# A change to a kernel

A Trainium2 kernel in raw Bass. Each change is traced through the code before it is run; then its result is given, and at the end why.

## The inputs

From the reference program:

~~~python
D_MODEL = 2048
BATCH = 1
SEQ = 256
DEPTH = 1
SB_HEADS = 8
SB_HEAD_DIM = 128
SB_WIDTH = SB_HEADS * SB_HEAD_DIM
MLA_HEADS = 8
MLA_NOPE_DIM = 128
MLA_ROPE_DIM = 64
MLA_V_DIM = 128
MLA_Q_RANK = 512
MLA_KV_RANK = 256
MLA_WIDTH = MLA_HEADS * MLA_V_DIM
MLA_QK_DIM = MLA_NOPE_DIM + MLA_ROPE_DIM
MIX_WIDTH = SB_WIDTH + MLA_WIDTH
ROPE_THETA = 10000.0
Q_BLOCK = 128
IN_PROJ_WIDTH = 3 * SB_WIDTH + MLA_Q_RANK + MLA_KV_RANK + MLA_ROPE_DIM
IN_SPLITS = [SB_WIDTH, 2 * SB_WIDTH, 3 * SB_WIDTH, 3 * SB_WIDTH + MLA_Q_RANK,
             3 * SB_WIDTH + MLA_Q_RANK + MLA_KV_RANK]
PEER_HEADS = 8
PEER_N_KEYS = 128
PEER_N_EXPERTS = PEER_N_KEYS * PEER_N_KEYS
PEER_QUERY_DIM = 256
PEER_HALF = PEER_QUERY_DIM // 2
PEER_TOPK = 16
PEER_CHUNK = 128
NORM_EPS = 1e-6
kernel_name = "hymba_sba_mla_peer_adaln_block"
_drawn_inputs = setup_inputs
def setup_inputs(seed: int = 0) -> dict:
    key = jax.random.key(seed)
    ks = jax.random.split(key, 24)
    f32 = jnp.float32
    D = D_MODEL
    def nrm(k, shape, scale):
        return jax.random.normal(k, shape, f32) * scale
    def gain(k, shape):
        return 1.0 + 0.02 * jax.random.normal(k, shape, f32)
    offset = jax.random.randint(ks[2], (BATCH, 1), 0, 1024, dtype=jnp.int32)
    positions = (offset + jnp.arange(SEQ, dtype=jnp.int32)[None, :]).astype(jnp.int32)
    return {
        "x": nrm(ks[0], (BATCH, SEQ, D), 1.0),
        "c": nrm(ks[1], (BATCH, D), 1.0),
        "positions": positions,
        "w_ada": nrm(ks[3], (DEPTH, D, 6 * D), D ** -0.5),
        "b_ada": nrm(ks[4], (DEPTH, 6 * D), 0.02),
        "norm1_g": gain(ks[5], (DEPTH, D)),
        "w_in": nrm(ks[6], (DEPTH, D, IN_PROJ_WIDTH), D ** -0.5),
        "mla_q_norm_g": gain(ks[7], (DEPTH, MLA_Q_RANK)),
        "w_uq": nrm(ks[8], (DEPTH, MLA_Q_RANK, MLA_HEADS * MLA_QK_DIM), MLA_Q_RANK ** -0.5),
        "mla_kv_norm_g": gain(ks[9], (DEPTH, MLA_KV_RANK)),
        "w_ukv": nrm(ks[10], (DEPTH, MLA_KV_RANK, MLA_HEADS * (MLA_NOPE_DIM + MLA_V_DIM)), MLA_KV_RANK ** -0.5),
        "out_norm_sba_g": gain(ks[11], (DEPTH, SB_WIDTH)),
        "out_norm_mla_g": gain(ks[12], (DEPTH, MLA_WIDTH)),
        "w_o": nrm(ks[13], (DEPTH, MIX_WIDTH, D), MIX_WIDTH ** -0.5),
        "norm2_g": gain(ks[14], (DEPTH, D)),
        "w_peer_q": nrm(ks[15], (DEPTH, D, PEER_HEADS * PEER_QUERY_DIM), D ** -0.5),
        "peer_keys1": nrm(ks[16], (DEPTH, PEER_HEADS, PEER_N_KEYS, PEER_HALF), PEER_HALF ** -0.5),
        "peer_keys2": nrm(ks[17], (DEPTH, PEER_HEADS, PEER_N_KEYS, PEER_HALF), PEER_HALF ** -0.5),
        "peer_u": nrm(ks[18], (DEPTH, PEER_N_EXPERTS, D), D ** -0.5),
        "peer_v": nrm(ks[19], (DEPTH, PEER_N_EXPERTS, D), PEER_HEADS ** -0.5),
        "final_norm_g": gain(ks[20], (D,)),
    }
def setup_inputs(seed=0):
    import zlib
    import numpy as np
    out = dict(_drawn_inputs(seed))
    spreads = {}
    factors = {'norm1_g': 3.943,
     'mla_q_norm_g': 8.0,
     'mla_kv_norm_g': 4.349,
     'out_norm_sba_g': 14.246,
     'out_norm_mla_g': 14.623,
     'norm2_g': 10.403,
     'final_norm_g': 8.47}
    for name, (base, spread) in spreads.items():
        noise = np.random.default_rng([zlib.crc32(name.encode()), seed]).standard_normal(out[name].shape)
        drawn = base * np.exp(spread * noise) if base else spread * noise
        out[name] = __import__('jax').numpy.asarray(drawn.astype(out[name].dtype))
    for name, factor in factors.items():
        out[name] = (out[name] * factor).astype(out[name].dtype)
    return out
~~~

## The kernel

This version passes the check below. Parts that the changes do not touch are left out, as marked.

~~~python
import math
from contextlib import ExitStack
import numpy as np
import concourse.bass as bass
from concourse import mybir
ALU = mybir.AluOpType
ACT = mybir.ActivationFunctionType
AX = mybir.AxisListType
F32 = mybir.dt.float32
F32R = mybir.dt.float32r
I32 = mybir.dt.int32
U32 = mybir.dt.uint32
P = 128
D = 2048
KC = D // P
T = 256
TT = T // P
H = 8
QR, KVR, ROPE, HALF = 512, 256, 64, 32
NK = 128
TOPK = 16
SB_SCALE = 128 ** -0.5
MLA_SCALE = 192 ** -0.5
EPS = 1e-6
NEG = -1e30
NTILES = NK
SLOTS = TT * H * TOPK
QJOBS = TT * H
QUAD = 32
QUADS = P // QUAD
GROUPS = TOPK // QUADS
KB = 1024
# ... lines 33 to 39 stand in the diff
BATCH = 8
BATCHES = P // BATCH
def build(nc, x, c, positions, w_ada, b_ada, norm1_g, w_in, mla_q_norm_g, w_uq, mla_kv_norm_g,
          w_ukv, out_norm_sba_g, out_norm_mla_g, w_o, norm2_g, w_peer_q, peer_keys1, peer_keys2,
          peer_u, peer_v, final_norm_g, dense_u, dense_v, out):
    ctx = ExitStack()
    nc_sem = lambda name: ctx.enter_context(nc.semaphore(name))
    BASE = 16512
    A, B, C, E = BASE, BASE + 128 * KB, BASE + 172 * KB, BASE + 196 * KB
    def at(name, offset, shape, dtype=F32):
        return nc.alloc_sbuf_tensor_at(name, shape, dtype, offset=offset)
    e_next = [E]
    def small(name, shape, dtype=F32):
        size = 4 * int(np.prod(shape[1:]))
        t = at(name, e_next[0], shape, dtype)
        e_next[0] += (size + 31) // 32 * 32
        return t
    ring = [at(f"ring{s}", A + 32 * KB * s, [P, 32 * KB // 4]) for s in range(2)]
    xs = at("xs", A + 96 * KB, [P, TT, D])
    sbq = at("sbq", A + 96 * KB, [P, H, T])
    sbk = at("sbk", A + 104 * KB, [P, H, T])
    x2 = at("x2", A + 96 * KB, [P, TT, D])
    s_all = at("s_all", B, [P, TT, 2 * H, NK])
    hT = at("hT", B, [P, KC, T])
    hT_low = at("hT_low", B, [P, KC, T], F32R)
    hT_high = at("hT_high", A + 112 * KB, [P, KC, T], F32R)
    win_high = [at(f"win_high{b}", o, [P, 1024], F32R)
                for b, o in enumerate((B + 16 * KB, B + 20 * KB, C + 8 * KB, C + 12 * KB))]
    ada_first = [at(f"ada_first{b}", o, [P, 2, 512]) for b, o in enumerate(
        [B + 24 * KB, B + 28 * KB, C, C + 4 * KB, C + 16 * KB, C + 20 * KB] + [A + (32 + 4 * k) * KB for k in range(8)])]
    first_acc = [at(f"first_acc{b}", o, [P, 2, 512]) for b, o in enumerate((A + 124 * KB, B + 32 * KB))]
    opened = [[at(f"opened{k}_{b}", A + (64 + 24 * b + 8 * k) * KB, [P, 2048]) for k in range(3)] for b in range(2)]
    ada_late = [at(f"ada_late{b}", A + (64 + 8 * b) * KB, [P, D]) for b in range(3)]
    ada_last = [at(f"ada_last{b}", o, [P, D]) for b, o in enumerate((B + 16 * KB, B + 24 * KB, C + 16 * KB))]
    ada_acc = at("ada_acc", A + 88 * KB, [P, D])
    mix = at("mix", A + 112 * KB, [P, 2 * H, T])
    h2T = at("h2T", A + 112 * KB, [P, KC, T])
    qnT = at("qnT", B, [P, H, T])
    knT = at("knT", B + 8 * KB, [P, H, T])
    vm = at("vm", B + 16 * KB, [P, TT, H * P])
    sbv = at("sbv", B + 24 * KB, [P, TT, H * P])
    qpeT = at("qpeT", B + 32 * KB, [P, H // 2, T])
    kpeT = at("kpeT", B + 36 * KB, [P, 2, T])
    tri = at("tri", B + 38 * KB, [P, P])
    mask_sb = at("mask_sb", B + 38 * KB + 512, [P, P])
    mask_mla = at("mask_mla", B + 39 * KB, [P, 3 * P])
    trig = at("trig", B + 40 * KB + 512, [P, 8, TT * HALF])
    lat = at("lat", C, [P, TT, QR + KVR + ROPE])
    cqT = at("cqT", C + 7 * KB, [P, QR // P, T])
    ckvT = at("ckvT", C + 11 * KB, [P, KVR // P, T])
    qpe = at("qpe", C + 13 * KB, [P, TT, H * ROPE])
    kpad = at("kpad", C + 17 * KB, [P, 2, TT, P])
    vrow = at("vrow", B + 36 * KB, [P, 2, P])
    junk = at("junk", B + 24 * KB, [P, QR])
    za = [at(f"za{k}", C + 4608 * k, [P, 3, 384]) for k in range(2)]
    ma = [at(f"ma{k}", C + 9216 + 3072 * k, [P, 2, 384]) for k in range(2)]
    sq = at("sq", C + 9216 + 6144, [P, 2, T])
    xs2 = at("xs2", C, [P, TT, D])
    g1b = at("g1b", C + 16 * KB, [P, D])
    knat = at("knat", B, [P, 2, H, P])
    ring_low = [at(f"ring_low{s}", A + 32 * KB * s, [P, 32 * KB // 4], F32R) for s in range(2)]
    mix_high_part = at("mix_high_part", C, [P, 2 * H, T], F32R)
    mix_low_part = at("mix_low_part", A + 112 * KB, [P, 2 * H, T], F32R)
    wo_high = [at(f"wo_high{b}", B + (8 + 4 * b) * KB, [P, 1024], F32R) for b in range(4)]
    tmpo = at("tmpo", B + 40 * KB, [P, 2, 512])
    junk2 = at("junk2", B + 24 * KB, [P, 512])
    kT = at("kT", B + 32 * KB, [P, 2 * H, P])
    pq = at("pq", B + 40 * KB, [P, 2, 2, T])
    h2 = at("h2", C, [P, TT, D])
    g2b = at("g2b", A + 112 * KB, [P, D])
    fgb = [at(f"fgb{b}", o, [P, D // 2]) for b, o in enumerate((B + 4 * KB, B + 40 * KB))]
    v_rows = [at(f"v_rows{b}", A + (16 + 8 * b) * KB, [P, D]) for b in range(6)]
    u_rows = [at(f"u_rows{b}", A + (64 + 8 * b) * KB, [P, D]) for b in range(4)]
    dense_rows = [at(f"dense_rows{b}", o, [P, D]) for b, o in enumerate(
# ... lines 114 to 123 stand in the diff
    ones = small("ones", [P, P])
    iota16 = small("iota16", [P, TOPK])
    vcA = small("vcA", [P, P])
    vcB = small("vcB", [P, 54])
    modc = small("modc", [P, 96])
    cact = small("cact", [P, KC])
    a1c = small("a1c", [P, KC])
    a2c = small("a2c", [P, KC])
    posi = small("posi", [P, TT], I32)
    st = small("st", [P, 16])
    mxd = small("mxd", [P, 2, 8])
    rs_g = small("rs_g", [P, 2 * TT])
    expert = small("expert", [P, TT * H, TOPK], U32)
    gate = small("gate", [P, QJOBS, TOPK])
    gate_sum = small("gate_sum", [P, TT * H])
    hidden = small("hidden", [P, 4, TOPK])
    hidden_half = small("hidden_half", [P, 4, TOPK])
    kept = small("kept", [P, 2, TOPK])
    sparse = small("sparse", [P, TOPK], U32)
    halves = small("halves", [P, TT, 2, H, TOPK])
    iota128 = small("iota128", [P, NK])
    rt = at("rt", e_next[0], [P, 2, H * HALF])
    ident32 = small("ident32", [P, QUAD])
    expert_rows = small("expert_rows", [P, QJOBS, GROUPS, QUADS], U32)
    weight_rows = small("weight_rows", [P, 2, GROUPS, QUADS])
    tk_v = small("tk_v", [P, 3, TOPK])
    tk_i = small("tk_i", [P, 3, TOPK], U32)
    tk_ab = small("tk_ab", [P, 2, TOPK], U32)
    tk_f = small("tk_f", [P, 2, TOPK])
    tk_at = small("tk_at", [P, 2, TOPK])
    diag = [small(f"diag{b}", [P, QUAD]) for b in range(TOPK)]
    assert e_next[0] <= 229368, e_next[0]
    ps = nc.alloc_psum_tensor("ps", [P, 8, 512], F32)
    cand = ps[:, 4, :].rearrange("p (k n) -> p k n", k=2)
    oh = ps[:, 5, :].rearrange("p (s r) -> p s r", r=TOPK)
    rest = ps[:, 5, 0:NK]
    filled = [nc_sem(f"bank{b}_filled") for b in range(8)]
    emptied = [nc_sem(f"bank{b}_emptied") for b in range(8)]
    unit, used = {}, [0] * 8
    def plan(names, banks):
        for k, name in enumerate(names):
            b = banks[k % len(banks)]
            unit[name] = (b, used[b])
            used[b] += 1
    def take(pe, name):
        b, o = unit[name]
        if o:
            pe.wait_ge(emptied[b], o)
        return ps[:, b, :]
    def fill(ins, name):
        ins.then_inc(filled[unit[name][0]], 1)
    def full(eng, name):
        b, o = unit[name]
        eng.wait_ge(filled[b], o + 1)
        return ps[:, b, :]
    def empty(ins, name):
        ins.then_inc(emptied[unit[name][0]], 1)
    def copied(eng, name):
# ... lines 182 to 194 left out
    ring_loaded = [[nc_sem(f"ring{s}_{half}_half_loaded") for half in ("first", "second")] for s in range(2)]
# ... lines 196 to 247 left out
    def ada_sums(lo, hi):
        for k in range(lo, hi):
# ... lines 250 to 257 left out
    def ada_finish(part):
        nc.vector.wait_ge(ada_columns, part - 1)
        lo, hi = KC * part, KC * part + KC
        nc.vector.tensor_tensor(modc[:, lo:hi], ps[:, 7, lo:hi], vcA[:, 32 + lo:32 + hi],
# ... lines 262 to 288 left out
    plan([f"{name}_{i}" for name, _, _ in IN_ITEMS for i in range(2)], [0, 1, 2, 3, 4, 5])
    plan(["cqT0", "cqT1", "ckvT", "kpeT"] + [f"uq{u}" for u in range(4)] + ["qpe0", "qpe1"]
         + [f"kn{u}" for u in range(4)] + [f"vm{u}" for u in range(4)] + ["qpeT0", "qpeT1"], [4, 5, 0, 1, 2, 3])
    for n, (name, _, _) in enumerate(IN_ITEMS[3:]):
# ... lines 293 to 301 left out
    plan([f"w{n}_{g}_{t}" for n in range(4) for g in range(2) for t in range(TT) if n or g]
# ... lines 303 to 307 left out
    plan([f"S{i}" for i in range(DENSE)] , [6, 7])
    plan([f"g2b{g}" for g in range(4)] + [f"fg{g}" for g in range(4)], [4, 5])
    for t in range(TT):
        plan([f"slots{t}"], [6])
        plan([f"dw{t}_{b}" for b in range(BATCHES)], [7, 6])
# ... lines 313 to 330 left out
    class Pair:
# ... lines 332 to 340 left out
        def of(self, part, k, lo=0, n=None):
            return part[:, k, lo:self.width if n is None else lo + n]
# ... lines 343 to 358 left out
    opened_loaded = [[nc_sem(f"opened{k}_{b}_loaded") for b in range(2)] for k in range(len(OPENING))]
# ... lines 360 to 379 left out
        return ps[:, 7 - j % 2, :]
    def summed_columns(j):
        nc.tensor.wait_ge(first_steps, KC * (j + 1))
        for s in range(2):
            for b in range(4):
                o = KC * s + 4 * j + b
                ins = nc.tensor.matmul(first_bank(j)[:, o:o + 1], first_acc[j % 2][:, s, P * b:P * b + P], ones[:, 0:1],
                                       start=(s == 0 and b == 0), stop=True, skip_group_check=True)
        ins.then_inc(first_columns, 1)
    def opened_read_through(eng, j, k):
        if j == 3:
            full(eng, f"{OPENING[k]}_1")
        else:
            eng.wait_ge(opened_read, len(OPENING) * j + k + 1)
    WIDTH = {name: width for name, _, width in IN_ITEMS}
    COL = {name: col for name, col, _ in IN_ITEMS}
    ADA_IN, ADA_OUT = 71, 86
    ada_after = {c: (37 + (c - 4) * 11 // 18, 37 + (c - 3) * 11 // 18) for c in range(4, 22)}
    ada_after.update({c: (48 + (c - 25) * 11 // 15, 48 + (c - 24) * 11 // 15) for c in range(25, 40)})
    JOBS = 2 * H
    neg_abs, log_term, decay_ready, log_weight, weight_exp, weights_ready = map(
        nc_sem, ("neg_abs", "log_term", "decay_ready", "log_weight", "weight_exp", "weights_ready"))
    row_max, row_exp, probs_ready, squares_ready, squares_summed, x2_loaded = map(
        nc_sem, ("row_max", "row_exp", "probs_ready", "squares_ready", "squares_summed", "x2_loaded"))
    SCALED, DECAY, WEIGHT = 0, 1, 2
    PROB, PROBT = 0, 1
    def diagonals(ap):
        return ap.rearrange("p (b n) -> p b n", n=P)[:, 0:3:2, :]
    def steps(k, *stages):
        return [(s, k - lag) for lag, s in stages if 0 <= k - lag < JOBS]
    grp_norm, x2_mixed, x2_part, x2_squared, x2_norm, xs2_act, xs2_vec = map(
        nc_sem, ("grp_norm", "x2_mixed", "x2_part", "x2_squared", "x2_norm", "xs2_act", "xs2_vec"))
    mix_high, mix_low = nc_sem("mix_high"), nc_sem("mix_low")
    a2_ready, keys_loaded = map(nc_sem, ("a2_ready", "keys_loaded"))
    def h2_evict(eng, u):
        bank = full(eng, f"h2T{u}")
        for k in range(2):
            ch = 2 * u + k
            if eng is nc.scalar:
                ins = nc.scalar.activation(h2T[:, ch, :], bank[:, T * k:T * k + T], ACT.Identity,
                                           bias=modc[:, SH2 + ch:SH2 + ch + 1], scale=a2c[:, ch:ch + 1])
            else:
                ins = nc.vector.tensor_scalar(h2T[:, ch, :], bank[:, T * k:T * k + T], a2c[:, ch:ch + 1],
                                              modc[:, SH2 + ch:SH2 + ch + 1], ALU.mult, ALU.add)
        empty(ins, f"h2T{u}")
    u_landed = [nc_sem(f"u_rows{b}_landed") for b in range(len(u_rows))]
    v_landed = [nc_sem(f"v_rows{b}_landed") for b in range(len(v_rows))]
    dense_landed = [nc_sem(f"dense_rows{b}_landed") for b in range(2)]
    first_dense_landed = nc_sem("first_dense_rows_landed")
    spare_landed = [nc_sem(f"spare_rows{b}_landed") for b in range(len(spare_rows))]
    tail_landed = nc_sem("tail_rows_landed")
    groups_used = nc_sem("v_row_groups_used")
    experts_ready, experts_spread, shifted, exponents, gates_ready, dots, activated, weighted, weights_spread, diagonal, summed, ident32_ready, halves_joined = map(
        nc_sem, ("experts_ready", "experts_spread", "shifted", "exponents", "gates_ready", "dots", "activated", "weighted",
                 "weights_spread", "diagonal", "summed", "ident32_ready", "halves_joined"))
    one_hots, row_hots, dense_used, dense_summed, dense_taken, dense_added = map(
        nc_sem, ("one_hots", "row_hots", "dense_used", "dense_summed", "dense_taken", "dense_added"))
    y_taken, y_added, y_squared, y_var, y_std, y_rstd, y_done, out_stored = map(
        nc_sem, ("y_taken", "y_added", "y_squared", "y_var", "y_std", "y_rstd", "y_done", "out_stored"))
# ... lines 439 to 450 stand in the diff
        return max(QUADS * g + LAG, min(QUADS * g + LEAD, between))
    def gather_key(n):
        if n < 2:
            return 24
        if n < len(v_rows):
            return 31
        if n >= LAST:
            return SLOTS
        if TAIL <= n < TAIL + 6:
            return TAIL_FREE + (n - TAIL) // 4
        ahead = AHEAD[(n >= SPARE[0][0]) + (n >= SPARE[0][1])]
        key = max(TAIL_FREE if n >= TAIL else 0, group_order(n // QUADS) + n % QUADS - ahead)
        return max(key, group_order(row_before[n] // QUADS) + 4) if row_before[n] is not None else key
    def diagonal_key(g):
        q, m = divmod(g, GROUPS)
        if q == QJOBS - 1:
            return QUADS * g + 8
        return max(26 if q == 0 else TOPK * (q + 1) + 5 + m, group_order(g - GROUPS) + 2 if g >= GROUPS else 0)
    def group_key(g):
        return max(group_order(g), diagonal_key(g))
    def tile_key(i):
        return 22 + 2 * i
# ... lines 473 to 479 stand in the diff
        return (i for i in range(count) if key(i) == n)
    row_places = list(zip(v_rows + spare_rows, v_landed + spare_landed))
    row_slots = [[] for _ in row_places]
    row_home, row_before = {}, {}
    for n in list(range(TAIL)) + list(range(TAIL + 4, LAST)):
        if TAIL + 4 <= n < TAIL + 6:
            b = len(v_rows) + n - TAIL - 4
        else:
            open_now = list(range(len(v_rows))) + [len(v_rows) + k for k, (first, end) in enumerate(SPARE) if first <= n < end]
            b = min(open_now, key=lambda b: row_slots[b][-1] if row_slots[b] else -1)
        row_home[n], row_before[n] = (b, len(row_slots[b])), row_slots[b][-1] if row_slots[b] else None
        row_slots[b].append(n)
    def last_before_tail(b):
        return [n for n in row_slots[b] if n < TAIL][-1]
    def v_slot(n):
        if n >= LAST:
            b = n - LAST
            return u_rows[b], u_landed[b], 16 * (SLOTS // len(u_rows) + 1)
        if TAIL <= n < TAIL + 4:
            return tail_rows[n - TAIL], tail_landed, 64
        b, use = row_home[n]
        return (*row_places[b], 16 * (use + 1))
    def group_used(eng, g):
        eng.wait_ge(groups_used, g + 1)
# ... lines 504 to 510 stand in the diff
        b, use = (s - 3) % 2, (s - 3) // 2
        return dense_rows[b], dense_landed[b], use
    def dense_rows_used(eng, s):
        if s < DENSE:
            full(eng, f"S{s}")
        else:
            eng.wait_ge(dense_used, s - DENSE + 1)
    def dense_arrived(s):
        rows, landed, use = dense_place(s)
        nc.tensor.wait_ge(landed, 16 * (use + 1))
        return rows
    with nc.Block() as block:
        @block.sync
        def _(sp):
            for k, vecs in enumerate((VA, VB)):
                for v, r, n in vecs:
                    sp.dma_start(vrow[r:r + n, k, :], v[0].rearrange("(r q) -> r q", q=P)).then_inc(vec_loaded, 16)
            for i in range(4):
                first_load(sp, i)
            sp.dma_start(xs[:, :, :], x_view).then_inc(x_loaded, 16)
            for i in range(4, KC):
                first_load(sp, i)
            def open_item(k, name, j):
                w = opened[j % 2][k][:, :].rearrange("p (kc n) -> p kc n", kc=4)
                if j == 1 and k == 0:
                    full(sp, "xT7")
                if j >= 2:
                    opened_read_through(sp, j - 2, k)
                sp.dma_start(w[:, :, 0:WIDTH[name]], win_view[:, 4 * j:4 * j + 4, COL[name]:COL[name] + WIDTH[name]])\
                    .then_inc(opened_loaded[k][j % 2], 16)
            for j in range(4):
                for k, name in enumerate(OPENING):
                    open_item(k, name, j)
                    if j < 3:
                        for i in range(3 * k, 3 * k + 3):
                            first_load(sp, KC * (j + 1) + i)
                if j < 3:
                    for i in range(9, KC):
                        first_load(sp, KC * (j + 1) + i)
            for name, col, width in IN_ITEMS[3:]:
                if name == IN_ITEMS[4][0]:
                    sp.wait_ge(first_steps, 4 * KC)
                for half in range(2):
                    load_half(sp, name, half, win_view, col, width)
            load_group(sp, "w_uq", wuq_view, 0, H * 192, QR // P)
            load_group(sp, "w_ukv", wukv_view, 0, 2 * n_in, KVR // P)
            for n in range(2):
                for half in range(2):
                    load_half(sp, f"w_o{n}", half, wo_view, 512 * n)
            full(sp, "z14")
            sp.dma_start(x2[:, :, :], x_view).then_inc(x2_loaded, 16)
            for half in range(2):
                load_half(sp, "w_o2", half, wo_view, 1024)
            for s, k in enumerate((peer_keys1, peer_keys2)):
                sp.dma_start(knat[:, s, :, :], k[0].rearrange("h n q -> n h q")).then_inc(keys_loaded, 16)
            for half in range(2):
                load_half(sp, "w_o3", half, wo_view, 1536)
            for n in range(2):
# ... lines 569 to 574 left out
            for s in range(2 * DENSE):
                rows, landed, _ = dense_place(s)
# ... lines 577 to 580 left out
                if DENSE <= s < DENSE + 2:
                    group_used(sp, last_before_tail(len(v_rows) + (s - 3) % 2) // QUADS)
                src = dense_u[tile_of(s)] if s < DENSE else dense_v[s - DENSE]
                sp.dma_start(rows[:, :], src).then_inc(landed, 16)
            out_view = out[0].rearrange("(t p) d -> p t d", p=P)
            for t, lo, hi in ((0, 0, 2), (0, 2, 4), (1, 0, 2), (1, 2, 3), (1, 3, 4)):
                sp.wait_ge(y_done, 4 * t + hi)
                sp.dma_start(out_view[:, t, 512 * lo:512 * hi], x2[:, t, 512 * lo:512 * hi]).then_inc(out_stored, 16)
            sp.wait_ge(out_stored, 80)
        @block.gpsimd
        def _(pool):
# ... lines 592 to 648 left out
            def gather_v(n):
# ... lines 650 to 656 left out
                buf, landed, _ = v_slot(n)
                if n >= LAST:
                    pool.wait_ge(dots, n + 1)
                elif TAIL <= n < TAIL + 6:
                    pool.wait_ge(dense_used, DENSE)
                elif row_before[n] is not None:
                    group_used(pool, row_before[n] // QUADS)
                elif n >= len(v_rows):
                    full(pool, f"S{DENSE - 1}")
# ... lines 666 to 675 left out
        def _(pe):
# ... lines 677 to 689 left out
            banks = {name: [take(pe, f"{name}_{i}") for i in range(2)] for name in OPENING}
            for j in range(4):
                for k, name in enumerate(OPENING):
# ... lines 693 to 695 left out
                    for ch in range(4 * j, 4 * j + 4):
# ... lines 697 to 701 left out
                        if name[0] == "c":
                            for t in range(TT):
                                ins = nc.tensor.matmul(banks[name][t][:, 0:width], hT[:, ch, P * t:P * t + P], w[:, ch % 4, 0:width],
                                                       start=(ch == 0), stop=last)
                                if last:
                                    fill(ins, f"{name}_{t}")
                        else:
                            for b in range(4):
# ... lines 710 to 712 left out
                                if last and b % 2:
                                    fill(ins, f"{name}_{b // 2}")
# ... lines 715 to 718 left out
            for n, (name, _, width) in enumerate(IN_ITEMS[3:]):
                banks = [take(pe, f"{name}_{i}") for i in range(2)]
                for m in range(PAIRS):
# ... lines 722 to 725 left out
                    for part, mine in ((w.high, (hT_high, hT_low)), (w.low, (hT_high,))):
                        for k in range(2):
                            ch = 2 * m + k
                            for h in mine:
                                first, last = ch == 0 and part is w.high and h is hT_high, ch == KC - 1 and part is w.low
                                if name[0] == "v":
                                    for t in range(TT):
                                        ins = nc.tensor.matmul(banks[t][:, 0:width], h[:, ch, P * t:P * t + P], w.of(part, k),
                                                               start=first, stop=last)
                                        if last:
                                            fill(ins, f"{name}_{t}")
                                else:
                                    for b in range(4):
# ... lines 739 to 741 left out
                                        if last and b % 2:
                                            fill(ins, f"{name}_{b // 2}")
# ... lines 744 to 871 left out
            for n in range(4):
                for m in range(PAIRS):
                    w = Pair(f"w_o{n}", PAIRS * n + m, m, wo_high)
                    g = m // (PAIRS // 2)
                    if m % (PAIRS // 2) == 0:
                        banks = [take(pe, f"w{n}_{g}_{t}") for t in range(TT)]
# ... lines 878 to 882 left out
                    def product(part, k, mixed, t):
# ... lines 884 to 887 left out
                        if h % H == H - 1 and part is w.low:
                            fill(ins, f"w{n}_{g}_{t}")
# ... lines 890 to 932 left out
            for u in range(H):
                name, bank = f"w_pq{u // 2}", take(pe, f"p{u}")
                for m in range(PAIRS):
# ... lines 936 to 939 left out
                    for k in range(2):
                        ch = 2 * m + k
                        for s in range(2):
                            lo = 512 * ch + P * (2 * (u % 2) + s)
                            ins = nc.tensor.matmul(bank[:, T * s:T * s + T], ring[item[name][0]][:, lo:lo + P], h2T[:, ch, :],
# ... lines 945 to 960 left out
            def row_group(g):
# ... lines 962 to 964 left out
                for n in range(QUADS * g, QUADS * g + QUADS):
                    _, landed, count = v_slot(n)
# ... lines 967 to 985 left out
            def spread_row(name, columns, lo):
                for g in range(4):
                    bank = take(pe, f"{name}{g}")
                    for q in range(4):
                        col = columns[:, lo + 4 * g + q:lo + 4 * g + q + 1]
# ... lines 991 to 999 left out
            def scattered(i):
                t, b = divmod(i, BATCHES)
                bank = take(pe, f"dw{t}_{b}")
                pe.wait_ge(one_hots, i + 1)
                pe.wait_ge(row_hots, i + 1)
                for k in range(BATCH):
                    o = bank[:, DENSE * k:DENSE * k + DENSE]
                    ins = nc.tensor.matmul(o, low_hot[i % 2][:, k, :], high_hot[i % 2][:, k, :], start=True, stop=True)
                fill(ins, f"dw{t}_{b}")
            def dense_products(j):
# ... lines 1010 to 1015 left out
                rows = dense_arrived(DENSE + j)
# ... lines 1017 to 1025 left out
            for n in range(SLOTS + 40):
                for g in due(group_key, ALL_GROUPS, n):
                    row_group(g)
                for i in due(tile_key, DENSE, n):
                    tile_scores(i)
                if n == G2_KEY:
                    pe.wait_ge(experts_ready, QJOBS)
                    spread_row("g2b", modc, G2)
                if n == piece_key(DENSE - 1) + 6:
# ... lines 1035 to 1041 left out
                for j in due(piece_key, DENSE, n):
                    dense_products(j)
        @block.scalar
        def _(act):
# ... lines 1046 to 1062 left out
            for u in range(8):
                bank = full(act, f"xT{u}")
                empty(nc.scalar.copy(hT[:, 2 * u:2 * u + 2, :].rearrange("p k t -> p (k t)"), bank), f"xT{u}")
            def latent(t, name, lo, n):
                empty(nc.scalar.copy(lat[:, t, lo:lo + n], full(act, f"{name}_{t}")[:, 0:n]), f"{name}_{t}")
            def heads_out(name, i):
                dst, h = (sbq if name[0] == "q" else sbk), 4 * int(name[1]) + 2 * i
                empty(nc.scalar.copy(dst[:, h:h + 2, :].rearrange("p h t -> p (h t)"), full(act, f"{name}_{i}")), f"{name}_{i}")
            def values_out(name, t):
                g = int(name[1])
                empty(nc.scalar.copy(sbv[:, t, 512 * g:512 * g + 512], full(act, f"{name}_{t}")), f"{name}_{t}")
# ... lines 1074 to 1082 left out
            def latent_squares():
# ... lines 1084 to 1086 left out
                for t in range(TT):
                    for g, (lo, n) in enumerate(((0, QR), (QR, KVR))):
                        if t + g:
                            act_steps.wait(act)
                        ins = nc.scalar.activation(junk[:, 0:n], lat[:, t, lo:lo + n], ACT.Square,
# ... lines 1092 to 1104 left out
            for j in range(4):
# ... lines 1106 to 1110 left out
                for half, moved in enumerate((h_moved_vec, h_moved_act)):
# ... lines 1112 to 1115 left out
            for n, (name, _, _) in enumerate(IN_ITEMS[3:-1]):
                for i in range(2):
                    evicted[PAIRS * (n + 1) + 4 + i] = [(name, i)]
            for n, (name, _, width) in enumerate(IN_ITEMS[3:]):
# ... lines 1120 to 1132 left out
            for name, dst, gcol in [("cqT0", cqT[:, 0:2, :], 16), ("cqT1", cqT[:, 2:4, :], 18), ("ckvT", ckvT[:, :, :], 20)]:
# ... lines 1134 to 1137 left out
                empty(ins, name)
            empty(nc.scalar.copy(kpeT[:, :, :].rearrange("p h t -> p (h t)"), full(act, "kpeT")), "kpeT")
            for u in range(4):
                empty(nc.scalar.copy(qnT[:, 2 * u:2 * u + 2, :].rearrange("p h t -> p (h t)"), full(act, f"uq{u}")), f"uq{u}")
            nc.scalar.preload_act_table_set("natural_log_exp_and_others")
            for u in range(4):
                empty(nc.scalar.copy(knT[:, 2 * u:2 * u + 2, :].rearrange("p h t -> p (h t)"), full(act, f"kn{u}")), f"kn{u}")
            for u in range(4):
                t, g = u // 2, u % 2
                empty(nc.scalar.copy(vm[:, t, 512 * g:512 * g + 512], full(act, f"vm{u}")), f"vm{u}")
            for u in range(2):
                empty(nc.scalar.copy(qpeT[:, 2 * u:2 * u + 2, :].rearrange("p h t -> p (h t)"), full(act, f"qpeT{u}")), f"qpeT{u}")
            def scaled_scores(j):
                if j % 2 == 0:
                    b = full(act, f"z{j}")
                    empty(nc.scalar.activation(za[(j // 2) % 2][:, SCALED, :], b[:, 0:384], ACT.Copy, scale=SB_SCALE), f"z{j}")
# ... lines 1154 to 1168 left out
            def second(j):
# ... lines 1170 to 1174 left out
                else:
                    b = full(act, f"r{j}")
                    empty(nc.scalar.copy(ma[k][:, PROBT, :], b[:, 0:384]), f"r{j}")
            def head_out(j):
# ... lines 1179 to 1184 left out
                empty(nc.scalar.activation(m, b[:, 0:T], ACT.Copy, scale=vcB[:, g:g + 1]), f"o{j}")
# ... lines 1186 to 1188 left out
            def gate_rows_out():
                for g in range(4):
                    b = full(act, f"gb{g}")
                    empty(nc.scalar.copy(g1b[:, 512 * g:512 * g + 512], b), f"gb{g}")
# ... lines 1193 to 1195 left out
            def first_group(n, t):
# ... lines 1197 to 1199 left out
                empty(nc.scalar.activation(tmpo[:, t, :], b, ACT.Copy, scale=rs_g[:, t:t + 1]), f"w{n}_0_{t}")
# ... lines 1201 to 1226 left out
            for u in range(4):
                b = full(act, f"kT{u}")
                empty(nc.scalar.copy(kT[:, 4 * u:4 * u + 4, :].rearrange("p h n -> p (h n)"), b), f"kT{u}")
# ... lines 1230 to 1240 left out
            def query(u):
# ... lines 1242 to 1244 left out
                empty(nc.scalar.copy(pq[:, u % 2, :, :].rearrange("p s t -> p (s t)"), b), f"p{u}")
            def scores_out(u):
                b = full(act, f"sc{u}")
                empty(nc.scalar.copy(s_all[:, :, 2 * u:2 * u + 2, :], b.rearrange("p (s t n) -> p t s n", s=2, t=TT)), f"sc{u}")
            def token_rows_out(u):
                t, c = u // 4, u % 4
                empty(nc.scalar.copy(h2[:, t, 512 * c:512 * c + 512], full(act, f"h2_{u}")), f"h2_{u}")
# ... lines 1252 to 1327 left out
            def tile_out(i):
                empty(nc.scalar.activation(weight_tile(tile_of(i)), full(act, f"S{i}")[:, 0:T], ACT.Gelu), f"S{i}")
            def row_hot(i):
                t, b = divmod(i, BATCHES)
                if i >= 2:
                    full(act, f"dw{(i - 2) // BATCHES}_{(i - 2) % BATCHES}")
# ... lines 1334 to 1336 left out
                for k in range(BATCH):
                    ins = nc.scalar.activation(hot[:, k, :], iota128[:, :], ACT.Abs, scale=-1.0,
                                               bias=slot_rows[:, 1, BATCH * b + k:BATCH * b + k + 1])
# ... lines 1340 to 1342 left out
            def slots_out(t):
# ... lines 1344 to 1349 left out
                ins = nc.scalar.copy(slot_rows[:, :, :].rearrange("p k t -> p (k t)"), bank[:, 0:3 * P])
                empty(ins, f"slots{t}")
            for n in range(1, SLOTS + 40):
# ... lines 1353 to 1361 left out
                for m in range(GROUPS):
                    if n == TAIL + QUADS * (m + 1):
                        last_gelu(m)
                    if n == TAIL + QUADS * (m + 1) + 3:
# ... lines 1366 to 1368 left out
                for i in due(tile_key, DENSE, n - 1):
                    tile_out(i)
                if n == G2_KEY + 1:
                    group_used(act, last_before_tail(len(v_rows) + 2) // QUADS)
                    for g in range(4):
                        empty(nc.scalar.copy(g2b[:, 512 * g:512 * g + 512], full(act, f"g2b{g}")), f"g2b{g}")
                if n == piece_key(DENSE - 1) + 7:
                    for g in range(4):
                        empty(nc.scalar.copy(fgb[g // 2][:, 512 * (g % 2):512 * (g % 2) + 512], full(act, f"fg{g}")), f"fg{g}")
# ... lines 1378 to 1390 left out
        def _(dve):
# ... lines 1392 to 1396 left out
            empty(nc.vector.tensor_copy(vcA[:, :], ps[:, unit["vecA"][0], 0:P]), "vecA")
            full(dve, "vecB")
            empty(nc.vector.tensor_copy(vcB[:, :], ps[:, unit["vecB"][0], 0:54]), "vecB")
# ... lines 1400 to 1498 left out
            for n, (name, _, width) in enumerate(IN_ITEMS[3:]):
# ... lines 1500 to 1521 left out
            for t in range(TT):
# ... lines 1523 to 1532 left out
                empty(ins, f"qpe{t}")
# ... lines 1534 to 1542 left out
            def begin(j):
# ... lines 1544 to 1551 left out
                else:
# ... lines 1553 to 1556 left out
                    empty(nc.vector.tensor_tensor(s, b[:, 0:384], mask_mla[:, :], ALU.add), f"z{j}")
# ... lines 1558 to 1571 left out
            def second(j):
                h, k = j // 2, (j // 2) % 2
                if j % 2 == 0:
                    w = za[k][:, WEIGHT, :]
                    b = full(dve, f"r{j}")
                    empty(nc.vector.scalar_tensor_tensor(out=w, in0=b[:, 0:384], scalar=-1.0, in1=za[k][:, SCALED, :],
# ... lines 1578 to 1611 left out
            def second_added(t):
                cols, tmp = slice(1536, 2048), tmpo[:, t, :]
                b = full(dve, f"w3_1_{t}")
                empty(nc.vector.scalar_tensor_tensor(out=tmp, in0=b, scalar=rs_g[:, TT + t:TT + t + 1], in1=g1b[:, cols],
# ... lines 1616 to 1618 left out
            def residual(n, t):
# ... lines 1620 to 1623 left out
                empty(nc.vector.scalar_tensor_tensor(out=tmp, in0=b, scalar=rs_g[:, TT + t:TT + t + 1], in1=tmp,
# ... lines 1625 to 1731 left out
            def dot(n):
# ... lines 1733 to 1736 left out
                    copied(dve, "h2_3")
                if n == HALF_SLOTS:
                    copied(dve, "h2_7")
                if q < HALVED:
                    parts = [(0, D, hidden)]
                else:
                    parts = [(0, D // 2, hidden_half), (D // 2, D, hidden)]
                for lo, hi, total in parts:
                    ins = nc.vector.scalar_tensor_tensor(out=u_rows[b][:, lo:hi], in0=u_rows[b][:, lo:hi], scalar=1.0,
                                                         in1=h2[:, q // H, lo:hi], op0=ALU.mult,
                                                         op1=ALU.mult, accum_out=total[:, q % 4, k:k + 1])
                ins.then_inc(dots, 1)
                some = QUADS if q == QJOBS - 1 else TOPK
                if q >= HALVED and k % some == some - 1:
                    dve.wait_ge(dots, n + 1)
                    d, e = (a[:, q % 4, k + 1 - some:k + 1] for a in (hidden, hidden_half))
                    nc.vector.tensor_tensor(d, d, e, ALU.add).then_inc(halves_joined, 1)
            def gates(q):
                dve.wait_ge(exponents, q + 1)
                step(nc.vector.reciprocal(gate_sum[:, q:q + 1], gate_sum[:, q:q + 1]))
                nc.vector.tensor_scalar(gate[:, q, :], gate[:, q, :], gate_sum[:, q:q + 1], None, ALU.mult).then_inc(gates_ready, 1)
            def weights(q):
                d, k = hidden[:, q % 4, :], kept[:, q % 2, :]
                if q >= 2:
                    dve.wait_ge(weights_spread, q - 1)
                v.add(nc.vector.memset(k, 0.0))
                v.add(nc.vector.tensor_scalar(sparse[:, :], halves[:, q // H, 0, q % H, :], float(SPARSE), None, ALU.is_lt))
                dve.wait_ge(gates_ready, q + 1)
                dve.wait_ge(activated, q + 1)
                step(nc.vector.tensor_tensor(d, d, gate[:, q, :], ALU.mult))
                nc.vector.copy_predicated(k, sparse[:, :], d).then_inc(weighted, 1)
            def last_weights(m):
                q, some = QJOBS - 1, slice(QUADS * m, QUADS * m + QUADS)
                d, k = hidden[:, q % 4, some], kept[:, q % 2, some]
                if m == 0:
                    dve.wait_ge(weights_spread, q - 1)
                    dve.wait_ge(weighted, q)
                    v.add(nc.vector.memset(kept[:, q % 2, :], 0.0))
                    v.add(nc.vector.tensor_scalar(sparse[:, :], halves[:, q // H, 0, q % H, :], float(SPARSE), None, ALU.is_lt))
                    dve.wait_ge(gates_ready, q + 1)
                dve.wait_ge(activated, q + 1 + m)
                step(nc.vector.tensor_tensor(d, d, gate[:, q, some], ALU.mult))
                nc.vector.copy_predicated(k, sparse[:, some], d).then_inc(weighted, 1)
            def one_hot(i):
                t, b = divmod(i, BATCHES)
                tokens = slice(BATCH * b, BATCH * b + BATCH)
                if i >= 2:
                    full(dve, f"dw{(i - 2) // BATCHES}_{(i - 2) % BATCHES}")
                column = lambda a, n: a[:, tokens].unsqueeze(2).broadcast_to([P, BATCH, n])
                row = lambda a, n: a.unsqueeze(1).broadcast_to([P, BATCH, n])
                hot = high_hot[i % 2][:, :, :]
                if b == 0:
                    copied(dve, f"slots{t}")
                step(nc.vector.tensor_tensor(hot, row(iota128[:, SPARSE:NK], DENSE), column(slot_rows[:, 0, :], DENSE), ALU.is_equal))
                nc.vector.tensor_tensor(hot, hot, column(slot_rows[:, 2, :], DENSE), ALU.mult).then_inc(one_hots, 1)
            def gated(i):
                t, b = divmod(i, BATCHES)
                if i == 0:
                    copied(dve, f"S{DENSE - 2}")
# ... lines 1796 to 1804 stand in the diff
                    if t:
                        dve.wait_ge(dense_used, QUARTER * (c + 1))
                    else:
                        dve.wait_ge(dense_summed, c + 1)
                        copied(dve, "g2b3")
                    if c:
                        dve.wait_ge(dense_added, TT * c)
                    nc.vector.tensor_tensor(dense_sums[:, t, :], ps[:, 4 + t, :], g2b[:, cols], ALU.mult).then_inc(dense_taken, 1)
                dve.wait_ge(dense_taken, TT * (c + 1))
                dve.wait_ge(y_added, 4)
                for t in range(TT):
                    nc.vector.tensor_tensor(x2[:, t, cols], x2[:, t, cols], dense_sums[:, t, :], ALU.add).then_inc(dense_added, 1)
            def take_sums(t, c):
                cols = slice(512 * c, 512 * c + 512)
                if c < 3:
                    dve.wait_ge(summed, 3 * t + c + 1)
                else:
                    group_used(dve, HALF_GROUPS * (t + 1) - 1)
                if t == c == 0:
                    copied(dve, "g2b3")
                nc.vector.tensor_tensor(scaled[t][:, cols], ps[:, c, :], g2b[:, cols], ALU.mult).then_inc(y_taken, 1)
            def residual(t, c):
                cols = slice(512 * c, 512 * c + 512)
                dve.wait_ge(y_taken, 4 * t + c + 1)
                if t:
                    dve.wait_ge(dense_added, TT * 4)
                nc.vector.tensor_tensor(x2[:, t, cols], x2[:, t, cols], scaled[t][:, cols], ALU.add).then_inc(y_added, 1)
            def variance(t):
                dve.wait_ge(y_squared, 4 * t + 4)
                step(nc.vector.reduce_sum(st[:, t:t + 1], st[:, 8 + 4 * t:12 + 4 * t], AX.X))
                nc.vector.tensor_scalar(st[:, 2 + t:3 + t], st[:, t:t + 1], 1.0 / D, EPS, ALU.mult, ALU.add).then_inc(y_var, 1)
            def normed(t):
                dve.wait_ge(y_std, t + 1)
                nc.vector.reciprocal(st[:, 4 + t:5 + t], st[:, 2 + t:3 + t]).then_inc(y_rstd, 1)
                dve.wait_ge(y_rstd, t + 1)
                for c in range(4):
                    cols = slice(512 * c, 512 * c + 512)
                    nc.vector.scalar_tensor_tensor(out=x2[:, t, cols], in0=x2[:, t, cols], scalar=st[:, 4 + t:5 + t],
                                                   in1=fgb[c // 2][:, 512 * (c % 2):512 * (c % 2) + 512],
                                                   op0=ALU.mult, op1=ALU.mult).then_inc(y_done, 1)
            def serve(n):
                q, k = divmod(n, TOPK)
                if n < SLOTS:
                    dot(n)
                    if n == 6:
                        ada_finish(5)
                for job in range(1, QJOBS):
                    first, slots = retrieval_slots(job)
                    if 0 <= n - first < slots:
                        for part in range(RETRIEVAL * (n - first) // slots, RETRIEVAL * (n - first + 1) // slots):
                            retrieve(part, job)
                    if n == max(first + slots + 1, 31 + job):
                        gates(job)
                if n == 22:
                    gates(0)
                if n == 24 or 1 < q < QJOBS and k == 2:
                    weights(q - 1)
                for m in range(GROUPS):
                    if n == TAIL + QUADS * (m + 1) + 1:
# ... lines 1864 to 1873 left out
                for j in due(piece_key, DENSE, n - 2):
# ... lines 1875 to 1899 left out
def kernel(**inputs):
# ... lines 1901 to 1908 left out
    u = inputs["peer_u"][0][P * SPARSE:].reshape(DENSE, P, KC, P).transpose(0, 3, 2, 1)
    w = inputs["peer_v"][0][P * SPARSE:].reshape(QUARTER, PIECE, P, 4, 512).transpose(3, 0, 2, 1, 4)
    for name, a in (("dense_u", u), ("dense_v", w)):
        a = np.ascontiguousarray(a).reshape(DENSE, P, D)
# ... lines 1913 to 1918 left out
~~~

## The check

Each version is built for the chip and then run in the instruction-level simulator with its race detector on. The run must end, and the outputs must be finite and agree with the reference within bounds. A version can fail by a data race, a semaphore race, a deadlock, NaN or inf, wrong values, a read of memory that it has not written, or a refusal by the build. The simulator fills memory that was never written with NaN and refuses most reads of bytes that still belong to an earlier tile.

## Change 1, to the kernel above

~~~diff
--- before.py
+++ after.py
@@ -33,7 +33,7 @@
 HALF_SLOTS = SLOTS // TT
 HALF_GROUPS = HALF_SLOTS // QUADS
 ALL_GROUPS = SLOTS // QUADS
-DENSE = 36
+DENSE = 40
 SPARSE = NK - DENSE
 PIECE = 4
 QUARTER = DENSE // PIECE
@@ -114,10 +114,11 @@
         (A, A + 8 * KB, B + 16 * KB, B + 24 * KB, C + 16 * KB))]
     spare_rows = dense_rows[:2] + [at(f"spare_rows{b}", A + (112 + 8 * b) * KB, [P, D]) for b in range(2)]
     tail_rows = dense_rows[2:] + [at("tail_rows", B + 32 * KB, [P, D])]
-    dense_weight = [at("dense_weight0", B + 16 * KB, [P, 28, T]), at("dense_weight1", C + 16 * KB, [P, 8, T])]
+    dense_weight = [at("dense_weight0", B + 16 * KB, [P, 28, T]), at("dense_weight1", C + 16 * KB, [P, 8, T]), at("dense_weight2", B + 12 * KB, [P, 4, T])]
+    WEIGHT_TILES = 0, 28, 36, 40
     low_hot = [at(f"low_hot{b}", B + 4 * b * KB, [P, BATCH, NK]) for b in range(2)]
-    high_hot = [at(f"high_hot{b}", B + 8 * KB + 1152 * b, [P, BATCH, DENSE]) for b in range(2)]
-    slot_rows = at("slot_rows", B + 8 * KB + 4608, [P, 3, P])
+    high_hot = [at(f"high_hot{b}", B + 8 * KB + 1280 * b, [P, BATCH, DENSE]) for b in range(2)]
+    slot_rows = at("slot_rows", B + 8 * KB + 2560, [P, 3, P])
     dense_sums = at("dense_sums", B, [P, TT, 512])
     scaled = [at(f"scaled{t}", o, [P, D]) for t, o in enumerate((C, B + 8 * KB))]
     ident = small("ident", [P, P])
@@ -439,12 +440,12 @@
     LAST = SLOTS - len(u_rows)
     HALVED = 6
     LEAD, LAG = 31, 20
-    HOT_KEY, HOT_END = 99, 160
+    HOT_KEY, HOT_END = 107, 168
     LEAD_GROUPS, LAG_GROUPS = (HOT_KEY - LEAD) // QUADS, (HOT_END - LAG) // QUADS
     TAIL = SLOTS - TOPK
     TAIL_FREE = 254
-    SPARE = [(68, 116), (68, 116), (68, 108), (68, TAIL)]
-    G2_KEY = 138
+    SPARE = [(76, 124), (76, 124), (76, 116), (76, TAIL)]
+    G2_KEY = 146
     AHEAD = 5, 9, 6
     def group_order(g):
         between = HOT_KEY + (g - LEAD_GROUPS) * (HOT_END - HOT_KEY) // (LAG_GROUPS - LEAD_GROUPS)
@@ -473,7 +474,7 @@
     def batch_key(i):
         return HOT_KEY + 9 * i // 5 + (3 if i >= BATCHES else 0)
     def piece_key(j):
-        return 158 + 13 * j // 5
+        return 166 + 21 * j // 10
     def retrieval_slots(q):
         return (5 * q - 5, 5) if q < H else (5 * H - 5 + 4 * (q - H), 4)
     def due(key, count, n):
@@ -504,7 +505,8 @@
     def tile_of(i):
         return (i + 16) % 28 if i < 28 else i
     def weight_tile(tile):
-        return dense_weight[0][:, tile, :] if tile < 28 else dense_weight[1][:, tile - 28, :]
+        k = (tile >= WEIGHT_TILES[1]) + (tile >= WEIGHT_TILES[2])
+        return dense_weight[k][:, tile - WEIGHT_TILES[k], :]
     def dense_place(s):
         if s < 3:
             return dense_rows[2 + s], first_dense_landed, 2
@@ -1796,9 +1798,10 @@
                     copied(dve, f"S{DENSE - 1}")
                 g = full(dve, f"dw{t}_{b}")[:, 0:BATCH * DENSE].rearrange("p (t e) -> p e t", t=BATCH)
                 lo = P * t + BATCH * b
-                w0, w1 = (w[:, :, lo:lo + BATCH] for w in dense_weight)
-                nc.vector.tensor_tensor(w0, w0, g[:, 0:28, :], ALU.mult)
-                empty(nc.vector.tensor_tensor(w1, w1, g[:, 28:DENSE, :], ALU.mult), f"dw{t}_{b}")
+                for k, some in enumerate(dense_weight):
+                    w = some[:, :, lo:lo + BATCH]
+                    ins = nc.vector.tensor_tensor(w, w, g[:, WEIGHT_TILES[k]:WEIGHT_TILES[k + 1], :], ALU.mult)
+                empty(ins, f"dw{t}_{b}")
             def quarter_added(c):
                 cols = slice(512 * c, 512 * c + 512)
                 for t in range(TT):
~~~

### Trace

**1. The diff in order.**
- `DENSE` 36→40: hence `SPARSE` 88, `QUARTER` 10, bank units `S0..S39`, 80 dense loads, wider `high_hot`.
- New `dense_weight2` at B+12K, [P,4,T], and `WEIGHT_TILES`.
- `high_hot` stride 1152→1280; `slot_rows` moved from B+8K+4608 to B+8K+2560.
- `HOT_KEY, HOT_END`, `SPARE` and `G2_KEY` each move by 8.
- `piece_key` becomes `166 + 21 * j // 10`.
- `weight_tile` picks one of three tensors.
- `gated` loops over three weights; only the last instruction empties the bank.

**2. Byte layout.** `high_hot` holds 8·40·4 = 1280 bytes, so the two end at B+8K+2560. `slot_rows` is 3·128·4 = 1536 bytes and ends at B+8K+4096 = B+12K. `dense_weight2` is 4·256·4 = 4096 bytes, B+12K to B+16K, where `dense_weight0` begins; that one takes 28 KB up to B+44K = C. `dense_weight1` is C+16K to C+24K = E. Every boundary meets exactly. The small area does not grow.

**3. Who else uses B+12K..B+16K?** `s_all` covers B..B+16K: 8 KB per t, 512 bytes per row. B+12K onward is t=1, rows 8..15, the scores of heads 4..7, hence retrieval jobs 12..15. `scaled[1]` covers B+8K..B+16K. `wo_high[1]` and `[2]`, and the early `hT`, precede the scores. So there are two hazards: Gelu writes against retrieval's score reads, and `scaled[1]` writes against PE's weight reads.

**4. Can `tile_out(36)` overwrite scores still being read?** `retrieval_slots(15)` is (35+28, 4): serve steps 63..66. `tile_key(36)` = 94, so ACT writes tile 36 at n=95, after `full(act, "S36")`. PE issues S36 at 94, after row groups keyed at or below 94. Group 15 has order max(80, min(91, …)) = 91 and uses slots 60..63, whose weights come from `weights(3)`. `serve` calls that at q=4, k=2, n=66, below the `retrieve` loop. So `weighted` reaching 4 follows retrieval's last part in the strict-FIFO VectorE queue, and the products for those slots depend on it through `weights_spread` and `diagonal`. The waits inside `row_group` are partly left out, but its sums need that data. The path is DVE reads → weighted 4 → diagonal → PE group 15 → S36 → ACT. Ordered, with many slots to spare.

**5. `scaled[1]` against the dense products.** `take_sums(1, c)` waits `summed` ≥ 4, 5, 6, or for c=3 the last group. Group 63 has order max(272, …) = 272. `piece_key(39)` = 166+81 = 247. The Trainium skill's TensorE page says matmuls complete in program order, so `summed` at t=1 implies that pieces reading `dense_weight2` are finished, provided `summed` 4 comes with the second half's end. The same tensor already overlapped `slot_rows`. `dense_sums` (B..B+4K) and `fgb[0]` (B+4K..B+8K) do not touch the new bytes.

**6. Is the split in `gated` right?** Bank use is 8·40 = 320 of 512 floats. `g` is [P,40,8], sliced 0:28, 28:36, 36:40. `w` has shapes [P,28,8], [P,8,8], [P,4,8]; all match. Each instruction has one PSUM input, legal for VectorE. Could the bank be released too soon, since only the last of three increments `emptied`? VectorE is FIFO and the last also reads the bank, so its completion follows the earlier two. Weights of tiles 36..39 are written by ACT before: `copied(dve, "S38")` and `copied(dve, "S39")` guard i=0.

**7. `weight_tile`.** Tile 27: k=0, index 27. Tile 28: k=1, index 0. Tile 35: k=1, index 7. Tile 36: k=2, index 0. Tile 39: index 3. `tile_of` leaves 28 and up unchanged. Every tile is written once.

**8. One-hots and host data.** `iota128[:, 88:128]` is 40 wide and matches `row(..., DENSE)`. `sparse` tests `< 88`, complementary. `dense_u` takes rows from 128·88: 40·128 rows, reshaped (40,128,16,128). `dense_v` is (10,4,128,4,512), which reshapes to (40,128,2048). With 4 quarters of 10 pieces, 40 pieces result; `dense_used` reaches `DENSE`.

**9. Dense row parity.** In `dense_place`, s=40 gives b=37%2=1, s=41 gives b=0; formerly s=36 gave 1. The guard `group_used(sp, last_before_tail(len(v_rows) + (s - 3) % 2) // QUADS)` uses the same parity, so it names the matching spare buffer. Spare rows 0 and 1 are open for n in 76..123, and the last group concerned is at most 30, order 107+11·61//18 = 144, well before piece 0 at 166.

**10. Can Pool block on S39 in a cycle?** The first spare gather, n=76: `LEAD_GROUPS` = 19, order 107, key 107−9 = 98. It waits `full(pool, "S39")`, which PE issues at 100. Before that PE needs groups ordered ≤100: group 17, order 99, rows 68..71, gathered at keys 94..97. So Pool has issued them. Rows 72..75 serve group 18 at 103, later than S39. No cycle; the old gap (90 against 92) was equal.

**11. g2b and the one-hot window.** Spare 2 (A+112K, under `g2b`) closes at 116: last group ≤28, order 137, before G2_KEY 146; ACT also waits `group_used`. `batch_key(31)` = 107+55+3 = 165, one before piece 0 at 166. The relations equal the old ones shifted by 8.

**12. The faster piece schedule.** j=9 → 184, j=10 → 187, j=39 → 247; spacing is at least 2, so each n has at most one. `serve` takes `due(piece_key, DENSE, n - 2)`, so the first quarter's end is met by DVE at 186, before PE's piece 10 at 187. The bank handover inside `dense_products` is left out; its semaphores count pieces and quarters. The final `fg` spread is at 253, ACT's copy at 254. Tail gathers at key 254 wait `dense_used` 40, satisfied by PE at 247; groups up to 247 reach group 56 (245), whose rows were gathered earlier. No cycle appears.

**13. Weighing.** No printed line gives a fault. The riskiest access is ACT's Gelu write into `dense_weight2` over the scores; it is closed by group 15's dependence on `weights(3)`, placed after the `retrieve` loop at n=66. What remains is hidden lines that might hold a constant tied to 36 and the tight slot timing. The forecast is a pass.

Verdict before the run: it passes the check (chance of passing: 83 in 100).

### Result

The version passed the check. It also gave the right result on a Trainium2 chip.

## Why change 1 passed

A near version deadlocked:

~~~text
DeadlockException: Deadlock detected!
simulate(): machine quiescent with 25 timeline(s) still parked — deadlock:
  core 0 I-1102: parked on SemWait { wait: SyncWait { sync_type: semaphore, id: 107, ant_name: Some("bank7_filled"), wait_mode: sem_ge_imm, wait_value: Some(20), wait_reg: None }, receive_overhead_ns: 8 }
  core 0 I-11179: parked on SemWait { wait: SyncWait { sync_type: semaphore, id: 207, ant_name: Some("u_rows0_landed"), wait_mode: sem_ge_imm, wait_value: Some(400), wait_reg: None }, receive_overhead_ns: 7 }
[cut]
~~~

From that version to this one:

~~~diff
--- before.py
+++ after.py
@@ -445,6 +445,6 @@
     TAIL = SLOTS - TOPK
     TAIL_FREE = 254
-    SPARE = [(68, 116), (68, 116), (68, 108), (68, TAIL)]
-    G2_KEY = 138
+    SPARE = [(76, 124), (76, 124), (76, 116), (76, TAIL)]
+    G2_KEY = 146
     AHEAD = 5, 9, 6
     def group_order(g):
~~~

The place that could break is the first gather into a spare row buffer. With no `row_before`, `gather_v` runs `full(pool, f"S{DENSE - 1}")`, so Pool stops until PE fills `S39`, due at `tile_key(39)` = 100. Any row group that PE takes before that must not need a spare.

The near version kept `SPARE` opening at 68. The four empty spares then win `min(open_now, ...)`, so rows 68..71 go there, with keys 90..93. They are exactly group 17. With `HOT_KEY` 107, `LEAD_GROUPS` is 19, and `group_order(17)` is max(88, min(99, 100)) = 99. PE meets group 17 at 99 and waits for rows that Pool gathers only after S39 at 100: a cycle.

The message fits. `bank7_filled` at 20 is likely the wait for S39, the twentieth odd S unit. `u_rows0_landed` at 400 is likely VectorE at slot 96, starved by the stopped Pool; the message does not name the engines.

Here `SPARE` opens at 76: group 19 at 107, gather key 98, S39 at 100. Groups 17 and 18 use ordinary rows. The kernel before the change was safe with 68, since S35 came at 92 and group 17 at 99. The rule comes from the code: the first group using a spare must come after the last S tile.

The trace in hindsight. The forecast was right. Step 10 decided it: it found the Pool wait on S39 and set it against group 17 at 99 and the first spare group at 107, which is the order that the near version reversed. Two details are false. Step 10's keys 94..97 for rows 68..71 leave out the last line of `gather_key`: `row_before` is n − 6 there, so the keys are 95, 95, 99 and 99. Rows 70 and 71 thus have a later key than the first spare gather at 98, and "So Pool has issued them" does not follow from the keys; the Pool loop that orders the gathers is left out, and it is the clean run that shows no cycle here. Step 3 names `wo_high[2]`, which begins at B+16K, and misses `knT` and `hT_low`, which do cover B+12K..B+16K but precede the scores. The other recounts agree. Steps 4 and 5 leaned on left-out waits in `row_group` and on where `summed` rises, and step 12 on the left-out bank handover in `dense_products`; the clean run with the race detector settles these for the simulator, and the chip result was also right. The near diff also moves `G2_KEY`; the effect of that move by itself was not run.

To carry over. When a tile count grows and a queue's first use of a buffer waits on the last tile, recompute the key of that tile and of the first consumer group that needs the buffer: the consumer must come later on the engine that makes the tile.
